# A change to a kernel

A Trainium2 kernel in raw Bass. Each change is traced through the code before it is run; then its result is given, and at the end why.

## The inputs

From the reference program:

~~~python
D_MODEL = 1024
BATCH = 1
SEQ = 256
DEPTH = 1
CTX_LEN = 256
GRID_W = 64
FOURIER_W = 512
FOURIER_GROUPS = 8
RWKV_W = D_MODEL - FOURIER_W
HEAD = 64
N_HEADS = RWKV_W // HEAD
N_DIR = 2
DECAY_RANK = 64
ICLR_RANK = 64
GATE_RANK = 128
D_FF = 2816
RWKV_PROJ_W = 3 * RWKV_W + N_DIR * DECAY_RANK + N_DIR * ICLR_RANK + GATE_RANK
PROJ_W = FOURIER_W + RWKV_PROJ_W
NORM_EPS = 1e-6
GN_EPS = 64e-5
KK_EPS = 1e-12
N_META = 16
Q_BLOCK = 128
EPS = 1e-6
A_HEADS = 8
A_HEAD_DIM = 64
A_QK_WIDTH = A_HEADS * 2 * A_HEAD_DIM
A_V_WIDTH = A_HEADS * 2 * A_HEAD_DIM
B_HEADS = 8
B_KV_HEADS = 2
B_GROUP = B_HEADS // B_KV_HEADS
B_HEAD_DIM = 128
B_Q_WIDTH = B_HEADS * B_HEAD_DIM
B_KV_WIDTH = B_KV_HEADS * B_HEAD_DIM
ROPE_THETA = 10000.0
SPLITS = (A_QK_WIDTH, A_QK_WIDTH, A_V_WIDTH, B_Q_WIDTH, B_KV_WIDTH, B_KV_WIDTH, D_MODEL, D_MODEL)
IN_WIDTH = sum(SPLITS)
N_EXPERTS = 16
EXPERT_FF = 512
CAPACITY_FACTOR = 2
_drawn_inputs = setup_inputs
def setup_inputs(seed=0):
    out = dict(first_inputs(seed))
    for name, value in second_inputs(seed + 1).items():
        if name != "x":
            out[name + "_2"] = value
    return out
def setup_inputs(seed=0):
    import zlib
    import numpy as np
    out = dict(_drawn_inputs(seed))
    spreads = {}
    factors = {'c_ctx': 2.788,
     'decay_w2': 8.0,
     'iclr_a2': 4.795,
     'k_k': 5.703,
     'k_a': 3.854,
     'gn_g': 5.808,
     'gn_b': 6.207,
     'fourier_g': 3.351,
     'ffn_conv_b': 4.426,
     'g_mix_2': 2.984,
     'lambda_q1_2': 8.0,
     'lambda_k1_2': 2.685,
     'g_subln_2': 4.588,
     'g_qnorm_2': 8.0,
     'g_knorm_2': 8.0,
     'g_ffn_2': 3.752}
    for name, (base, spread) in spreads.items():
        noise = np.random.default_rng([zlib.crc32(name.encode()), seed]).standard_normal(out[name].shape)
        drawn = base * np.exp(spread * noise) if base else spread * noise
        out[name] = jnp.asarray(drawn.astype(out[name].dtype))
    for name, factor in factors.items():
        out[name] = (out[name] * factor).astype(out[name].dtype)
    return out
~~~

## The kernel

This version passes the check below. Parts that the changes do not touch are left out, as marked.

~~~python
from contextlib import ExitStack
import math
import numpy as np
import concourse.bass as bass
from concourse import mybir
ALU = mybir.AluOpType
ACT = mybir.ActivationFunctionType
AX = mybir.AxisListType.X
F32 = mybir.dt.float32
P = 128
D = 1024
KD = D // P
# ... lines 13 to 29 left out
L = META + TX
QC = ((0, 128), (128, 128), (256, 16))
AH = 8
BH = 8
NE = 16
EFF = 512
# ... lines 36 to 42 stand in the diff
    return 384 if b == W_OUT - 1 else 512
def block_rows(b):
    return 6 if b in (W_DOWN + 2, W_DOWN + 5) else 8
def constant_tables():
    t = {}
    i = np.arange(P)
    t["ident"] = np.eye(P)
# ... lines 50 to 56 left out
        before = (a < b) if d == 0 else (a > b)
        after = (a > b) if d == 0 else (a < b)
# ... lines 59 to 75 left out
    tt = np.arange(TX)
# ... lines 77 to 106 left out
def placed(names_and_widths):
    at, out = 0, {}
# ... lines 109 to 128 left out
        self.tensor, self.at, self.end = tensor, start, end
    def take(self, *shape):
        n = int(np.prod(shape))
        v = self.tensor[:, self.at:self.at + n]
        self.at += n
        assert self.at <= self.end, (self.at, self.end)
        if len(shape) == 2:
            return v.rearrange("p (a b) -> p a b", a=shape[0])
        if len(shape) == 3:
            return v.rearrange("p (a b c) -> p a b c", a=shape[0], b=shape[1])
        if len(shape) == 4:
            return v.rearrange("p (a b c d) -> p a b c d", a=shape[0], b=shape[1], c=shape[2])
        return v
# ... lines 142 to 162 left out
def two_blocks(nc, dram, out):
    with ExitStack() as ctx:
        mem = ctx.enter_context(nc.sbuf_tensor("mem", [P, (nc.sbuf_usable_end - nc.sbuf_base) // 64 * 16 - 16], F32))
        ps = ctx.enter_context(nc.psum_tensor("ps", [P, 8, 512], F32))
        sems = {}
        def S(name):
            if name not in sems:
                sems[name] = ctx.enter_context(nc.semaphore(name))
            return sems[name]
        def bank(b):
            return ps[:, b, :]
        total = mem.shape[1]
        whole = Places(mem, 0, total)
        ring_at = whole.at
# ... lines 177 to 179 left out
        mod = whole.take(48, 2)
        coef1 = whole.take(KD, 2)
        coef2 = whole.take(KD)
        cond = whole.take(KD, 2)
        cond_act = whole.take(KD, 2)
# ... lines 185 to 188 left out
        arena = whole.at
# ... lines 190 to 192 left out
        def prm(name, i=0, n=1):
            return params[:, PARAM[name] + i:PARAM[name] + i + n]
        ident = cst("ident")
        m1 = Places(mem, arena, total)
        h = m1.take(KD, TB)
        squares = m1.take(KD, TB)
        r = m1.take(NJ, TX)
        k = m1.take(NJ, TB)
        v = m1.take(NJ, TB)
        kk = m1.take(NJ, TB)
        four = m1.take(NJ, TX)
        cum = m1.take(2, NJ, TB)
        wd = m1.take(TB)
        ad = m1.take(TB)
        gd = m1.take(TX)
        y = m1.take(2, NJ, TX)
# ... lines 209 to 214 stand in the diff
        at_cum = Places(mem, 16384 + arena, total)
        assert at_cum.at == arena + 2 * KD * TB + NJ * TX + 3 * NJ * TB + NJ * TX
        spectrum = at_cum.take(2, NJ, 2 * P)
        mod_rows = at_cum.take(2, 512)
        at_y = Places(mem, at_cum.at + 1024 + 512 + 512 + 256, total)
# ... lines 220 to 222 left out
        ms = Places(mem, ring_at, ring_at + RING * WBLK)
        KB = [ms.take(NJ, 2, C) for _ in range(2)]
        KR = [ms.take(NJ, 2, 2, C) for _ in range(2)]
        RB = [ms.take(NJ, 2, C) for _ in range(2)]
        EC = [ms.take(NJ, C) for _ in range(2)]
        EP = [ms.take(NJ, C) for _ in range(2)]
        EI = [ms.take(NJ, C) for _ in range(2)]
        GM = [ms.take(NJ, 2, 2, C) for _ in range(2)]
        VU = [ms.take(NJ, P) for _ in range(2)]
# ... lines 232 to 237 stand in the diff
        EW = [x.rearrange("p (j c) -> p j c", j=NJ) for x in (wd, ad)]
        mp = Places(mem, arena + 16384, total)
        rw = mp.take(NJ, TX)
        bonus = mp.take(NJ, TX)
        ysq = mp.take(NJ, TX)
# ... lines 243 to 258 left out
        lam4 = Places(mem, m2.at - 2 * L, total).take(4, 64)
        expert_at = m2.at
# ... lines 261 to 304 left out
        for n in range(W_IN):
            last_use[n] = ("mod_rows", n + 1)
        dense = {"proj": (W_IN, W_OUT), "wout": (W_OUT, W_UP), "up": (W_UP, W_DOWN), "proj2": (W_IN2, W_A),
                 "branch_a": (W_A, W_B), "branch_b": (W_B, W_OUT2), "wout2": (W_OUT2, W_END)}
# ... lines 309 to 313 left out
        for n in range(6):
            last_use[W_DOWN + n] = ("down_read", n + 1)
        use = {b: S("ring%d" % (b % RING)) for b in range(RING)}
        def load_block(sp, b, free=True):
            if b >= RING and free:
                sp.wait_ge(S(last_use[b - RING][0]), last_use[b - RING][1])
            n = block_rows(b) * block_columns(b)
            sp.dma_start(ring[b % RING][:, 0:n], dram["weights"][b, :, 0:n]).then_inc(use[b % RING], 16)
# ... lines 322 to 332 left out
        JOBS = {"tiles_made": ("gram0", "gram1", "removalsT", "removals", "keys_turned", "values_turned", "A2",
                               "A2T", "A4", "Q1", "Q2", "inverse8", "M",
                               "MT", "M2", "M2T", "R1", "M4", "R2",
                               "held", "R3", "removed", "state_made"),
                "kept_by_scalar": ("keys_kept", "values_kept", "A2_kept", "A2T_kept", "A4_kept", "inverse8_kept",
                               "M_kept", "MT_kept", "M2_kept", "M2T_kept", "M4_kept", "held_kept",
                               "removed_kept"),
                "kept_by_vector": ("gram0_kept", "gram1_kept", "A_kept", "Q0_kept", "Q1_kept", "Q2_kept",
                               "R1_kept", "R2_kept", "R3_kept")}
# ... lines 342 to 346 left out
        def free_bank(engine, name, n, banks=4):
# ... lines 348 to 354 left out
            else:
                engine.wait_ge(S("proj_taken"), j - 11)
        @block.sync
        def _(sp):
            sp.dma_start(cond, dram["cond"]).then_inc(S("cond_in"), 16)
            sp.dma_start(tokens, dram["tokens"]).then_inc(S("tokens_in"), 16)
# ... lines 361 to 366 stand in the diff
                load_block(sp, b, free=b >= W_OUT + RING)
            for s in range(6):
                if s < 4:
                    b = W_END - RING + (s - W_END % RING) % RING
                    sp.wait_ge(S(last_use[b][0]), last_use[b][1])
                else:
                    sp.wait_ge(S("gffn_norm"), KD)
                sp.dma_start(eslots[s], dram["experts"][s, :, :]).then_inc(S("eslot%d" % s), 16)
            with sp.Fori(1, NE // 2) as i:
                for s in range(6):
                    sp.wait_ge(S(("gate", "up_e", "down_e")[s // 2]), i * (2 if s >= 4 else 1))
                    sp.dma_start(eslots[s], dram["experts"][bass.ds(i * 6 + s, 1), :, :]
                                 .rearrange("o p n -> (o p) n")).then_inc(S("eslot%d" % s), 16)
            sp.wait_ge(S("out_ready"), KD)
            sp.dma_start(out, H[:, :, META:L]).then_inc(S("out_written"), 16)
            sp.wait_ge(S("out_written"), 16)
        @block.tensor
        def _(pe):
            mm = nc.tensor.matmul
            def norm_sums(name, sq, chunks, n, b):
                for c in range(chunks):
                    pe.wait_ge(S("norm_squares"), NORMS[name][1] + c + 1)
                    last = mm(bank(b)[:, 0:n], cst("ones"), sq[:, c, 0:n], start=c == 0, stop=c == chunks - 1)
                last.then_inc(S("norm_sums"), 1)
            def dense_product(name, rhs, n, wait_rhs=None, banks=4, width=None, wait_bank=None):
                b0, b1 = dense[name]
                j = 0
                for b in range(b0, b1):
                    have_block(pe, b)
                    w = block_view(b)
                    for c in range(block_columns(b) // P):
# ... lines 398 to 403 left out
                        for kc in range(KD):
                            if j == 0 and wait_rhs:
                                wait_rhs(kc)
                            last = mm(bank(j % banks)[:, 0:nn], w[:, kc, c * P:(c + 1) * P], rr(kc),
                                      start=kc == 0, stop=kc == KD - 1)
# ... lines 409 to 412 left out
            def turn_mod(n):
                pe.wait_ge(S("mod_rows_kept"), n + 1)
                for c in range(4):
                    i = 4 * n + c
                    last = nc.tensor.transpose(bank(2)[:, 2 * i:2 * i + 2], mod_rows[0:2, n % 2, c * P:(c + 1) * P],
                                               ident[0:2, 0:2])
                last.then_inc(S("mod_turned"), 1)
            pe.wait_ge(S("cond_act"), 1)
            for n in range(W_IN):
                have_block(pe, n)
                if n >= 2:
                    pe.wait_ge(S("mod_rows_kept"), n - 1)
                for kc in range(KD):
                    last = mm(bank(n % 2)[0:2, :], cond_act[:, kc, :], block_view(n)[:, kc, :],
                              start=kc == 0, stop=kc == KD - 1)
                last.then_inc(S("mod_rows"), 1)
                if n >= 1:
                    turn_mod(n - 1)
            turn_mod(W_IN - 1)
            pe.wait_ge(S("mod_kept"), 1)
            dense_product("proj", None, None,
                          wait_rhs=lambda kc: pe.wait_ge(S("h_ready"), 2 * (kc + 1)),
                          width=lambda j: ((TX, lambda kc: h[:, kc, TC:TB]) if j < 8 or j == 18
                                           else (TB, lambda kc: h[:, kc, :])),
# ... lines 437 to 440 left out
            for w, src in ((decay_w, wd), (iclr_w, ad)):
                for d in range(2):
                    for j in range(NJ):
                        if n >= 2:
                            pe.wait_ge(S("lora_taken"), n - 1)
                        mm(bank(4 + n % 2), w[d * 64:d * 64 + 64, j * P:(j + 1) * P], src[d * 64:d * 64 + 64, :],
# ... lines 447 to 449 left out
            for t in range(2):
                for jj in range(2):
# ... lines 452 to 454 left out
                    for q in range(2):
                        j = 2 * jj + q
                        last = mm(bank(6 + n % 2)[:, q * 256:q * 256 + 256], four[:, j, t * P:(t + 1) * P],
# ... lines 458 to 460 left out
            for jj in range(2):
                pe.wait_ge(S("spectrum_kept"), 4)
                for q in range(2):
                    j = 2 * jj + q
                    i = 0
                    for t in range(2):
                        for part, table in ((0, "tok_cos%d"), (1, "tok_sin%d")):
                            last = mm(bank(6 + jj)[:, q * 256:q * 256 + 256], spectrum[:, t, j, part * P:(part + 1) * P],
# ... lines 469 to 471 left out
            for j in range(NJ):
# ... lines 473 to 477 left out
                mm(bank(4), cst("headones"), kk_sq[:, j % 2, :], start=True, stop=True).then_inc(S("kk_sums"), 1)
            pe.wait_ge(S("mixed_kept"), 2)
            norm_sums("four", squares_f, NJ, TX, 6)
            pe.wait_ge(*norm_root("four"))
            pe.wait_ge(S("kk_root"), NJ)
# ... lines 483 to 488 stand in the diff
                flat = lambda x: x.rearrange("p h c -> p (h c)")
                def tiles(name, b, one, *waits):
                    for d in range(2):
                        for w in waits:
                            pe.wait_ge(*turn(w, s, d))
                        for j in range(NJ):
                            last = one(d, j, B(d, b)[:, j * P:(j + 1) * P])
# ... lines 496 to 501 stand in the diff
                            pe.wait_ge(S("keys_staged"), s * 16 + 8 * (d + 1))
                            pe.wait_ge(S("reads_staged"), 2 * at(d))
                            if outputs:
                                pe.wait_ge(S("outs_staged"), 2 * at(d) - 16)
                        for j in (2 * q, 2 * q + 1):
                            last = mm(B(d, q)[:, (j % 2) * 2 * P:(j % 2) * 2 * P + cols], flat(KB[d][:, j, :, :]),
                                      KR[d][:, j, :, :, :].rearrange("p a h c -> p (a h c)")[:, 0:cols],
                                      start=True, stop=True)
                        last.then_inc(turns_of("gram%d" % q), 1)
                tiles("removalsT", 2, lambda d, j, o: mm(o, flat(RB[d][:, j, :, :]), flat(KR[d][:, j, 0, :, :]),
                                                         start=True, stop=True))
                tiles("removals", 3, lambda d, j, o: mm(o, flat(KR[d][:, j, 0, :, :]), flat(RB[d][:, j, :, :]),
                                                        start=True, stop=True))
                tiles("keys_turned", 0, lambda d, j, o: nc.tensor.transpose(o, flat(KB[d][:, j, :, :]), ident),
                      "gram0_kept", "gram1_kept")
                tiles("values_turned", 1, lambda d, j, o: nc.tensor.transpose(o[0:64, :], V0[d][:, j, :], ident))
                tiles("A2", 2, product(B1, B2), "A_kept")
                tiles("A2T", 3, product(B2, B1))
                tiles("A4", 0, product(B4, B3), "A2_kept", "A2T_kept", "keys_kept")
                tiles("Q1", 1, product(B3, Q), "values_kept", "Q0_kept")
                tiles("Q2", 2, product(B1, Q), "A4_kept", "Q1_kept")
                tiles("inverse8", 3, lambda d, j, o: nc.tensor.transpose(o, Q[d][:, j, :], ident), "Q2_kept")
                tiles("M", 0, product(B5, B2), "inverse8_kept")
                tiles("MT", 1, product(B2, B5))
                tiles("M2", 2, product(B4, B3), "M_kept", "MT_kept")
                tiles("M2T", 3, product(B3, B4))
                tiles("R1", 0, product(B3, Q))
                tiles("M4", 1, product(B5, B1), "M2_kept", "M2T_kept")
                tiles("R2", 2, product(B1, Q), "R1_kept")
                for d in range(2):
                    for j in range(NJ):
                        for p in range(2):
                            o = B(d, 3)[64 * p:64 * p + 64, j * C:(j + 1) * C]
# ... lines 535 to 541 stand in the diff
                    for j in range(NJ):
                        for p in range(2):
# ... lines 544 to 549 stand in the diff
                        last = mm(B(d, 0)[:, j * P:(j + 1) * P], KBT[d][:, j, :], VU[d][:, j, :], start=True, stop=True)
                    last.then_inc(turns_of("state_made"), 1)
                    if outputs:
                        for j in range(NJ):
                            for p in range(2):
                                o = B(d, 3)[64 * p:64 * p + 64, j * C:(j + 1) * C]
# ... lines 556 to 568 stand in the diff
                   start=True, stop=True).then_inc(S("bonus_sums"), 1)
            pe.wait_ge(S("y_sum"), 1)
            for j in range(NJ):
                mm(bank(2 + j // 2)[:, (j % 2) * TX:(j % 2 + 1) * TX], cst("headones"), y[:, 0, j, :],
                   start=True, stop=True).then_inc(S("mean_sums"), 1)
            pe.wait_ge(S("gate_in"), 16)
            for j in range(NJ):
                mm(bank(4 + j // 2)[:, (j % 2) * TX:(j % 2 + 1) * TX], gate_w[:, j * P:(j + 1) * P], gd,
                   start=True, stop=True).then_inc(S("gates"), 1)
            pe.wait_ge(S("y_squares"), 1)
            for j in range(NJ):
                mm(bank(6 + j // 2)[:, (j % 2) * TX:(j % 2 + 1) * TX], cst("headones"), ysq[:, j, :],
                   start=True, stop=True).then_inc(S("var_sums"), 1)
            pe.wait_ge(S("rw_ready"), 1)
            dense_product("wout", lambda kc: four[:, kc, :] if kc < NJ else rw[:, kc - NJ, :], TX)
            norm_sums("norm2", sq2, KD, TX, 7)
            pe.wait_ge(S("wout_taken"), KD)
            dense_product("up", lambda kc: h2[:, kc, :], TX,
                          wait_rhs=lambda kc: pe.wait_ge(S("h2_ready"), kc + 1),
                          wait_bank=lambda e, j: e.wait_ge(S("ffn_taps"), 8 * (j + 1)))
            for half in range(2):
                for q in range(3):
                    b = W_DOWN + 3 * half + q
                    have_block(pe, b)
                    for c in range(4):
# ... lines 594 to 596 left out
                        for kc in range(block_rows(b)):
                            last = mm(bank(4 * half + c)[:, 0:TX], block_view(b)[:, kc, c * P:(c + 1) * P],
                                      g[:, 8 * q + kc, :], start=q == 0 and kc == 0,
                                      stop=q == 2 and kc == block_rows(b) - 1)
# ... lines 601 to 606 left out
            dense_product("proj2", lambda kc: u[:, kc, :], L,
                          wait_rhs=lambda kc: pe.wait_ge(S("gmix_norm"), kc + 1))
            pe.wait_ge(S("proj2_taken"), 52)
            n = 0
            for e in range(10):
# ... lines 612 to 614 left out
                for t, (t0, nt) in enumerate(QC):
                    last = nc.tensor.transpose(bank(n % 4)[0:nt, t * P:(t + 1) * P], src[:, t0:t0 + nt], ident)
                last.then_inc(S("V_turned"), 1)
                n += 1
            for e in range(10):
# ... lines 620 to 622 left out
                mm(bank(4)[:, 0:L], cst("ones"), sqq[e % 2], start=True, stop=True).then_inc(S("head_sums"), 1)
            for e in range(10):
# ... lines 625 to 628 left out
                mm(bank(5 + e % 2)[:, 0:L], cst2("rotate"), src, start=True, stop=True).then_inc(S("qk_turned"), 1)
# ... lines 630 to 678 left out
            for e in range(AH):
# ... lines 680 to 682 left out
                mm(bank(4)[:, 0:L], cst("ones"), sqq[e % 2], start=True, stop=True).then_inc(S("head_sums"), 1)
            pe.wait_ge(S("attended_kept"), 16)
            dense_product("branch_a", lambda kc: oa[:, kc, :], L,
                          wait_rhs=lambda kc: pe.wait_ge(S("oa_normed"), kc + 1))
            pe.wait_ge(S("branch_a_taken"), KD)
            dense_product("branch_b", lambda kc: ob[:, kc, :], L, wait_bank=lambda e, j: e.wait_ge(
# ... lines 689 to 776 left out
        def per_channel(cols, n, width):
            return bc(cols.rearrange("p (n o) -> p n o", o=1), P, n, width)
# ... lines 779 to 783 left out
        def _(act):
            A = nc.scalar.activation
            act.dma_start(params, dram["params"]).then_inc(S("params_in"), 16)
            act.dma_start(decay_w, dram["decay_w2"]).then_inc(S("lora_in"), 16)
            act.dma_start(iclr_w, dram["iclr_a2"]).then_inc(S("lora_in"), 16)
            act.dma_start(gate_w, dram["gate_g2"]).then_inc(S("gate_in"), 16)
# ... lines 790 to 797 left out
            A(cond_act, cond, ACT.Silu).then_inc(S("cond_act"), 1)
            act.wait_ge(S("tokens_in"), 16)
            norm("norm1", tokens, squares, KD, TB, 7, root, EPS)
            for n in range(W_IN):
                act.wait_ge(S("mod_rows"), n + 1)
                if n >= 2:
                    act.wait_ge(S("mod_turned"), n - 1)
                A(mod_rows[0:2, n % 2, :], bank(n % 2)[0:2, :], ACT.Copy).then_inc(S("mod_rows_kept"), 1)
            for c in range(KD):
                for half in range(2):
                    act.wait_ge(S("h_scaled"), 2 * c + half + 1)
                    x = h[:, c, half * TC:(half + 1) * TC]
                    A(x, x, ACT.Identity, bias=mod[:, c, 1 - half:2 - half]).then_inc(S("h_ready"), 1)
            for j in range(19):
                act.wait_ge(S("proj"), j + 1)
                b = bank(j % 4)
                if j < 4:
                    A(four[:, j, :], b[:, 0:TX], ACT.Copy).then_inc(S("proj_taken"), 1)
                elif j < 16:
                    dst = r[:, j - 4, :] if j < 8 else k[:, j - 8, :] if j < 12 else v[:, j - 12, :]
                    n = TX if j < 8 else TB
                    A(dst, b[:, 0:n], ACT.Copy, scale=prm("conv", 12 + j - 4)).then_inc(S("conv_mid"), 1)
                elif j == 16:
                    A(wd, b, ACT.Tanh).then_inc(S("proj_taken"), 1)
                elif j == 17:
                    A(ad, b, ACT.Copy).then_inc(S("proj_taken"), 1)
# ... lines 824 to 826 left out
            for dst, base in ((cum_before, "w0"), (iclr, "a0")):
                for d in range(2):
                    for j in range(NJ):
                        act.wait_ge(S("lora"), n + 1)
                        A(dst[:, d, j, :], bank(4 + n % 2), ACT.Sigmoid, bias=prm(base, NJ * d + j))\
                            .then_inc(S("lora_taken"), 1)
                        n += 1
            for n in range(4):
                act.wait_ge(S("spectrum"), n + 1)
                t, jj = n // 2, n % 2
                A(spectrum[:, t, 2 * jj:2 * jj + 2, :], bank(6 + n % 2).rearrange("p (q c) -> p q c", q=2), ACT.Copy)\
                    .then_inc(S("spectrum_kept"), 1)
            for jj in range(2):
                act.wait_ge(S("mixed"), jj + 1)
                A(four[:, 2 * jj:2 * jj + 2, :], bank(6 + jj).rearrange("p (q c) -> p q c", q=2), ACT.Copy)\
# ... lines 842 to 854 left out
            act.wait_ge(S("kk_recip"), NJ)
            norm("four", four, squares_f, NJ, TX, 6, root, EPS, width=FW)
            def steps(s, outputs):
                at = lambda d: 2 * s + d + 1
                for d in range(2):
                    t = token_at(s, d, outputs)
# ... lines 861 to 866 stand in the diff
                        for w in waits:
                            act.wait_ge(*turn(w, s, d))
                        A(dst[d], by_pair(4 * d + b, P), ACT.Copy, scale=scale).then_inc(turns_of(name + "_kept"), 1)
                for d in range(2):
                    act.wait_ge(*turn("keys_turned", s, d))
                    A(KBT[d], by_pair(4 * d, P), ACT.Copy, scale=cst("sign")).then_inc(turns_of("keys_kept"), 1)
                for d in range(2):
                    act.wait_ge(*turn("values_turned", s, d))
                    A(VU[d][0:64, :, :], by_pair(4 * d + 1, P)[0:64, :, :], ACT.Copy).then_inc(turns_of("values_kept"), 1)
# ... lines 876 to 878 left out
                keep("inverse8", 3, B2)
                keep("M", 0, B3)
                keep("MT", 1, B4)
                keep("M2", 2, B1)
                keep("M2T", 3, B5)
                keep("M4", 1, B2)
# ... lines 885 to 890 stand in the diff
                      ps[64:128, 4 * d + 1:4 * d + 3, 0:NJ * C].rearrange("p h (j c) -> p h j c", j=NJ), ACT.Copy).then_inc(turns_of("removed_kept"), 1)
                if outputs:
                    for d in range(2):
# ... lines 894 to 899 stand in the diff
                act.wait_ge(S("keys_staged"), 16 * s + 16)
            act.wait_ge(S("sums_before"), 2)
            with act.Fori(0, 4) as s:
                steps(s, False)
            with act.Fori(4, 8) as s:
# ... lines 905 to 910 left out
            for c in range(KD):
                act.wait_ge(S("h2_scaled"), c + 1)
                A(h2[:, c, :], h2[:, c, :], ACT.Identity, bias=mod[:, 24 + c, 0:1]).then_inc(S("h2_ready"), 1)
# ... lines 914 to 916 left out
            for j in range(2 * NG):
# ... lines 918 to 921 left out
                A(dst, bank(j % 4)[:, 0:TX], ACT.Identity, scale=prm("ffn_conv", 4 * 2 * NG + j),
                  bias=prm("ffn_b", j)).then_inc(S("ffn_mid"), 1)
# ... lines 924 to 928 left out
            for j in range(52):
# ... lines 930 to 933 left out
                A(dst, bank(j % 4)[:, 0:L], ACT.Sigmoid if j >= 36 else ACT.Copy).then_inc(S("proj2_taken"), 1)
# ... lines 935 to 962 left out
            def keep_weights(n):
                un = units[n]
                q0, nq = QC[un.tile]
                for m in range(un.maps):
# ... lines 967 to 974 left out
                    A(buf[0:16, 2, q0:q0 + nq], b[0:16, 2 * P:2 * P + nq], ACT.Copy).then_inc(S("weights_kept"), 1)
            def keep_attended(n):
                un = units[n]
                for m in range(un.maps):
# ... lines 979 to 981 left out
                    A(dst, bank(6 + hd % 2)[:, 0:L], ACT.Copy).then_inc(S("attended_kept"), 1)
# ... lines 983 to 995 left out
            for c in range(KD):
                act.wait_ge(S("u_turned"), c + 1)
                b = bank(1 + c % 2)
                A(utok[:, 0:2, c * P:(c + 1) * P], b[:, 0:2 * P].rearrange("p (t q) -> p t q", t=2), ACT.Copy)
                A(utok[0:16, 2, c * P:(c + 1) * P], b[0:16, 2 * P:3 * P], ACT.Copy).then_inc(S("utok_kept"), 1)
            for i in range(NE // 2):
                act.wait_ge(S("selT"), i + 1)
                act.wait_ge(S("places_turned"), 1)
                A(selT[:, i, :], bank(5 + i % 2)[:, 0:L], ACT.Copy).then_inc(S("selT_kept"), 1)
            def keep_gathered(i):
                for half in range(2):
                    act.wait_ge(S("gathered"), 2 * i + half + 1)
                    A(xsT[:, 4 * half:4 * half + 4, :], bank(half).rearrange("p (c s) -> p c s", c=4), ACT.Copy)\
                        .then_inc(S("xs_kept"), 1)
            def pair(i, more):
# ... lines 1011 to 1016 left out
                A(hidT, bank(2).rearrange("p (f s) -> p f s", f=4), ACT.Copy).then_inc(S("hidT"), 1)
                for half in range(2):
                    act.wait_ge(S("down_e"), 2 * i + half + 1)
                    A(yexp[:, half * 512:(half + 1) * 512], bank(4 + half), ACT.Copy).then_inc(S("y_e"), 1)
                act.wait_ge(S("hid"), i + 1)
            keep_gathered(0)
            with act.Fori(0, NE // 2 - 1) as i:
# ... lines 1024 to 1028 left out
        def _(dve):
            V_ = nc.vector
            tt, stt, ts = V_.tensor_tensor, V_.scalar_tensor_tensor, V_.tensor_scalar
            def apply_norm(name, src, dst, n, rt, rs, gain, done, chunks=KD):
# ... lines 1033 to 1035 left out
                for c in range(chunks):
                    stt(out=dst[:, c, :], in0=src[:, c, :], scalar=gain(c), in1=rs[:, 0:n], op0=ALU.mult,
                        op1=ALU.mult).then_inc(S(done), 1)
            dve.wait_ge(S("params_in"), 16)
            ts(ka_rest, prm("k_a", 0, NJ), -1.0, 1.0, ALU.mult, ALU.add)
            ts(ka_rest2, prm("k_a", 0, NJ), -2.0, 2.0, ALU.mult, ALU.add).then_inc(S("ka_rest"), 1)
# ... lines 1042 to 1054 stand in the diff
                for half in range(2):
                    t = slice(half * TC, (half + 1) * TC)
                    stt(out=h[:, c, t], in0=tokens[:, c, t], scalar=coef1[:, c, 1 - half:2 - half], in1=rstd[:, t],
                        op0=ALU.mult, op1=ALU.mult).then_inc(S("h_scaled"), 1)
            for q in range(12):
# ... lines 1060 to 1064 left out
                stt(out=dst[:, :, 1:TX], in0=src[:, :, 0:TX - 1], scalar=prm("conv", q), in1=dst[:, :, 1:TX],
                    op0=ALU.mult, op1=ALU.add).then_inc(S("conv_steps"), 1)
                dve.wait_ge(S("conv_steps"), 2 * q + 1)
                stt(out=dst[:, :, 0:TX - 1], in0=src[:, :, 1:TX], scalar=prm("conv", 24 + q), in1=dst[:, :, 0:TX - 1],
                    op0=ALU.mult, op1=ALU.add).then_inc(S("conv_steps"), 1)
            dve.wait_ge(S("conv_steps"), 24)
            for j in range(NJ):
                ts(kk[:, j, :], k[:, j, :], prm("k_k", j), None, ALU.mult).then_inc(S("kk_scaled"), 1)
# ... lines 1073 to 1080 left out
            apply_norm("four", four, four, TX, root, rstd, lambda c: prm("fourier_g", c), "four_norm", NJ)
            for d in range(2):
                dve.wait_ge(S("lora_taken"), 16)
                for j in range(NJ):
# ... lines 1085 to 1087 left out
                    last = V_.tensor_tensor_scan(o, keep, x, 0.0, ALU.mult, ALU.add)
# ... lines 1089 to 1096 left out
            def steps(s, outputs):
                at = lambda d: 2 * s + d + 1
                for d in range(2):
                    t = token_at(s, d, outputs)
                    dve.wait_ge(S("decays"), at(d))
# ... lines 1102 to 1104 left out
                    for p in range(2):
                        hp = slice(64 * p, 64 * p + 64)
                        tt(KR[d][hp, :, 0, p, :], kk[hp, :, bass.ds(t, C)], EP[d][hp, :, :], ALU.mult)\
                            .then_inc(S("reads_staged"), 1)
                        if outputs:
                            tt(KR[d][hp, :, 1, p, :], r[hp, :, bass.ds(t - TC, C)], EC[d][hp, :, :], ALU.mult)\
                                .then_inc(S("outs_staged"), 1)
                na = 2 if outputs else 1
# ... lines 1113 to 1119 left out
                for d in range(2):
                    dve.wait_ge(*turn("removalsT", s, d))
                    for dst, name, b in ((B1, "diagT%d", 2), (B5, "offT%d", 2), (B2, "diag%d", 3)):
# ... lines 1123 to 1127 left out
                for d in range(2):
                    dve.wait_ge(*turn("A_kept", s, d))
                    tt(Q[d], B1[d], bc(ident.rearrange("p (o c) -> p o c", o=1), P, NJ, P), ALU.add)\
                        .then_inc(turns_of("Q0_kept"), 1)
                before = "Q0_kept"
                for name, b in (("Q1", 1), ("Q2", 2), ("R1", 0), ("R2", 2), ("R3", 0)):
                    for d in range(2):
                        dve.wait_ge(*turn(name, s, d))
                        dve.wait_ge(*turn(before, s, d))
                        tt(Q[d], by_pair(4 * d + b, P), Q[d], ALU.add).then_inc(turns_of(name + "_kept"), 1)
                    before = name + "_kept"
                for d in range(2):
                    dve.wait_ge(*turn("state_made", s, d))
                    if outputs:
                        dve.wait_ge(S("y_made"), at(d) - 8)
                    tt(ST[d], by_pair(4 * d, P), ST[d], ALU.add).then_inc(S("state_kept"), 1)
                dve.wait_ge(S("state_kept"), 4 * s + 2)
                for d in range(2):
                    tt(ST[d], ST[d], EW[d], ALU.mult).then_inc(S("state_kept"), 1)
                dve.wait_ge(S("state_kept"), 4 * s + 4)
            with dve.Fori(0, 4) as s:
                steps(s, False)
            with dve.Fori(4, 8) as s:
                steps(s, True)
# ... lines 1152 to 1157 stand in the diff
                op1=ALU.add).then_inc(S("y_centred"), 1)
            dve.wait_ge(S("bonus_sums"), NJ)
            n(tt(bonus, four_chunks(0), v[:, :, TC:TB], ALU.mult))
            dve.wait_ge(S("var_root"), 1)
            n(V_.reciprocal(y[:, 1, :, :], y[:, 1, :, :]))
# ... lines 1163 to 1165 left out
            n(tt(y[:, 0, :, :], y[:, 0, :, :], per_channel(prm("gn_g", 0, NJ), NJ, TX), ALU.mult))
            n.wait(dve)
            n(tt(y[:, 0, :, :], y[:, 0, :, :], per_channel(prm("gn_b", 0, NJ), NJ, TX), ALU.add))
            n.wait(dve)
            n(tt(y[:, 0, :, :], y[:, 0, :, :], bonus, ALU.add))
# ... lines 1171 to 1173 left out
            for c in range(KD):
                dve.wait_ge(S("wout"), c + 1)
                stt(out=xres[:, c, :], in0=bank(c % 4)[:, 0:TX], scalar=mod[:, 16 + c, 0:1], in1=xres[:, c, :],
                    op0=ALU.mult, op1=ALU.add).then_inc(S("wout_taken"), 1)
            apply_norm("norm2", xres, h2, TX, root, rstd, lambda c: coef2[:, c:c + 1], "h2_scaled")
            n = Tally(S("ffn_taps"))
            for j in range(2 * NG):
# ... lines 1181 to 1183 left out
                for tap in range(9):
# ... lines 1185 to 1192 left out
                    n(stt(out=o, in0=src[:, r0 + dy:r1 + dy, c0 + dx:c1 + dx],
                          scalar=prm("ffn_conv", tap * 2 * NG + j), in1=o, op0=ALU.mult, op1=ALU.add))
            for c in range(KD):
# ... lines 1196 to 1200 left out
                stt(out=xres[:, c, :], in0=bank(4 * half + q)[:, 0:TX], scalar=mod[:, 40 + c, 0:1], in1=xres[:, c, :],
                    op0=ALU.mult, op1=ALU.add).then_inc(S("down_taken"), 1)
            apply_norm("final1", xres, H[:, :, META:L], TX, root, rstd, lambda c: prm("final_g", c), "H_ready")
            apply_norm("gmix", H, u, L, rt2, rs2, lambda c: prm("g_mix", c), "gmix_norm")
            n = Tally(S("lam_sums"))
            dve.wait_ge(S("lam_in"), 16)
            for q in range(2):
                n(V_.tensor_tensor_reduce(lam4[:, 2 * q, :], lam4[:, 2 * q, :], lam4[:, 2 * q + 1, :], 1.0, 0.0,
                                          ALU.mult, ALU.add, lam_s[:, q:q + 1]))
            ts(sub_gain, prm("subln"), 1.0 - LAM_INIT, None, ALU.mult).then_inc(S("sub_gain"), 1)
# ... lines 1211 to 1226 left out
            for e in range(10):
# ... lines 1228 to 1235 left out
                tt(qk(e), qk(e), sqq[e % 2], ALU.add).then_inc(S("qk_rotated"), 1)
# ... lines 1237 to 1245 left out
            def maxima_and_weights(n):
# ... lines 1247 to 1282 left out
                if old and old.diff:
                    weighed.wait(dve)
                    stt(out=e[0:oq, 0, :], in0=e[0:oq, 1, :], scalar=so[0:oq, 7:8], in1=e[0:oq, 0, :], op0=ALU.mult,
                        op1=ALU.add).then_inc(S("weights"), 1)
# ... lines 1287 to 1300 left out
            for j in range(KD):
                dve.wait_ge(S("wout2"), j + 1)
                tt(H[:, j, :], bank(j % 4)[:, 0:L], H[:, j, :], ALU.add).then_inc(S("wout2_taken"), 1)
# ... lines 1304 to 1371 left out
            def pair(i):
# ... lines 1373 to 1375 left out
                for c in range(KD):
                    dve.wait_ge(S("spread"), i * KD + c + 1)
                    tt(H[:, c, :], bank(6 + c % 2)[:, 0:L], H[:, c, :], ALU.add).then_inc(S("added"), 1)
# ... lines 1379 to 1383 left out
        def _(pool):
# ... lines 1385 to 1393 left out
            def steps(s, outputs):
                at = lambda d: 2 * s + d + 1
                n = Tally(S("keys_staged"), s * 16)
                for d in range(2):
                    t = token_at(s, d, outputs)
                    a = iclr[:, d, :, bass.ds(t, C)]
                    n(tt(T0[d], a, per_channel(prm("k_a", 0, NJ), NJ, C), ALU.mult))
                    n(tt(T1[d], a, kk[:, :, bass.ds(t, C)], ALU.mult))
                    n(G.tensor_copy(V0[d], v[:, :, bass.ds(t, C)]))
                    n.wait(pool)
                    n(tt(T0[d], T0[d], per_channel(ka_rest, NJ, C), ALU.add))
                    n.wait(pool)
                    n(tt(T0[d], T0[d], k[:, :, bass.ds(t, C)], ALU.mult))
                    n.wait(pool)
                    pool.wait_ge(S("decays"), at(d))
# ... lines 1409 to 1415 left out
            with pool.Fori(0, 4) as s:
                steps(s, False)
            with pool.Fori(4, 8) as s:
                steps(s, True)
            pool.wait_ge(S("state_kept"), 4 * 8)
            n = Tally(S("bonus_terms"))
            n(tt(t4, iclr[:, 0, :, TC:TB], iclr[:, 1, :, TC:TB], ALU.add))
            for other, op in ((per_channel(prm("k_a", 0, NJ), NJ, TX), ALU.mult),
                              (per_channel(ka_rest2, NJ, TX), ALU.add), (k[:, :, TC:TB], ALU.mult), (r, ALU.mult),
                              (per_channel(prm("r_k", 0, NJ), NJ, TX), ALU.mult)):
# ... lines 1426 to 1432 left out
            pool.dma_start(H[:, :, 0:META], dram["meta"]).then_inc(S("meta_in"), 16)
            pool.dma_start(late, dram["consts2"]).then_inc(S("consts2_in"), 16)
            pool.dma_start(lam4.rearrange("p a b -> p (a b)"), dram["lambdas"].to_broadcast([P, 256]))\
                .then_inc(S("lam_in"), 16)
            pool.wait_ge(S("branch_a"), 1)
            pool.dma_start(router, dram["router"]).then_inc(S("router_in"), 16)
def blocks_of(w, rows, columns):
    k, n = w.shape
    out = []
    for n0 in range(0, n, columns):
        for k0 in range(0, k, rows * P):
            part = w[k0:k0 + rows * P, n0:n0 + columns]
            r, c = part.shape[0] // P, part.shape[1]
            b = np.zeros((P, WBLK), w.dtype)
            b[:, :r * c] = part.reshape(r, P, c).transpose(1, 0, 2).reshape(P, r * c)
            out.append(b)
    return out
def by_channel(v):
    t, c = v.shape
    return np.ascontiguousarray(v.T.reshape(c // P, P, t).transpose(1, 0, 2))
def laid_out(i):
    i = {k: np.asarray(v) for k, v in i.items()}
    f = np.float32
    vec = lambda v: np.asarray(v).reshape(-1, P).T
    params = {
        "ada_b": i["ada_b"][0], "norm1_g": i["norm1_g"][0], "norm2_g": i["norm2_g"][0], "conv": i["rwkv_conv_w"][0],
        "w0": i["decay_w0"][0], "a0": i["iclr_a0"][0], "k_k": i["k_k"][0], "k_a": i["k_a"][0], "r_k": i["r_k"][0],
# ... lines 1460 to 1466 stand in the diff
    experts = []
    for e in range(0, NE, 2):
        experts += [blocks_of(i[n][0, e + k], r, c)[0] for n, r, c in
                    (("w_gate_2", 8, 512), ("w_up_2", 8, 512), ("w_down_2", 4, 1024)) for k in range(2)]
    table = constant_tables()
    return {
        "consts": np.ascontiguousarray(np.concatenate([table[n] for n in CONST], axis=1).astype(f)),
        "consts2": np.ascontiguousarray(np.concatenate([table[n] for n in CONST2], axis=1).astype(f)),
        "params": np.ascontiguousarray(np.concatenate([vec(params[n]) for n in PARAM], axis=1)),
        "cond": np.ascontiguousarray(np.stack([vec(i["c"][0]), vec(i["c_ctx"])], axis=2)),
# ... lines 1477 to 1482 stand in the diff
        "gate_g2": np.ascontiguousarray(i["gate_g2"][0]),
        "router": np.ascontiguousarray(i["w_router_2"][0].reshape(KD, P, NE).transpose(1, 0, 2)),
        "lambdas": np.concatenate([i[n] for n in ("lambda_q1_2", "lambda_k1_2", "lambda_q2_2", "lambda_k2_2")],
                                  axis=1),
    }
def kernel(**inputs):
# ... lines 1489 to 1492 left out
    dram = {k: nc.dram_tensor(k, v.shape, mybir.dt.from_np(v.dtype), kind="ExternalInput").ap()
            for k, v in arrays.items()}
    out = nc.dram_tensor("out", (P, KD, TX), F32, kind="ExternalOutput").ap()
    two_blocks(nc, dram, out)
    r = run_bass_kernel_spmd(nc, [arrays], core_ids=[0])
    got = r.results[0]["out"]
    return np.ascontiguousarray(got.transpose(2, 1, 0).reshape(1, TX, D))
~~~

## The check

Each version is built for the chip and then run in the instruction-level simulator with its race detector on. The run must end, and the outputs must be finite and agree with the reference within bounds. A version can fail by a data race, a semaphore race, a deadlock, NaN or inf, wrong values, a read of memory that it has not written, or a refusal by the build. The simulator fills memory that was never written with NaN and refuses most reads of bytes that still belong to an earlier tile. The race detector takes semaphore waits and drains, with what follows from them, as order. Queue order serves between TensorE's matmuls and transposes, except in the row-tile case below; on another engine it does not order a compute instruction's write after an earlier compute instruction's read, whatever the distance. It also counts as data races, when nothing orders them, two engines on one PSUM bank and 32-partition quadrant, reads included; two matmuls from different row tiles of one tiling mode into one bank and quadrant; and two Pool instructions in which different Q7 cores both read or both write the same 16 partitions, the cores being counted from each operand's start partition. A wait on an engine's compute instruction covers its earlier compute instructions. Most reads of SBUF or PSUM bytes last written under another tensor's name are refused, padding included.

## Change 1, to the kernel above

~~~diff
--- before.py
+++ after.py
@@ -36,7 +36,8 @@
 CAP = 2 * L // NE
 SLOTS = 64
 LAM_INIT = 0.8 - 0.6
-W_ADA, W_IN, W_OUT, W_UP, W_DOWN, W_IN2, W_A, W_B, W_OUT2, W_END = 0, 12, 17, 19, 30, 36, 49, 51, 53, 55
+W_ADA, W_IN, W_OUT, W_UP, W_DOWN, W_IN2, W_A, W_B, W_OUT2, W_END = 0, 4, 9, 11, 22, 28, 41, 43, 45, 47
+PIECE = 256
 RING = 4
 WBLK = 4096
 def block_columns(b):
@@ -209,6 +210,7 @@
         root = m1.take(TB)
         rstd = m1.take(TB)
         gate_w = m1.take(RW)
+        late_ada = m1.take(KD, PIECE)
         at_h = Places(mem, arena, total)
         cum_before = at_h.take(2, NJ, TB)
         iclr = at_h.take(2, NJ, TB)
@@ -232,6 +234,7 @@
         KBT = [ms.take(NJ, P) for _ in range(2)]
         Q = [ms.take(NJ, P) for _ in range(2)]
         B1, B2, B3, B4, B5 = ([ms.take(NJ, P) for _ in range(2)] for _ in range(5))
+        late_rows = ms.take(2, PIECE)
         spare = [tokens[:, i, 0:TC].rearrange("p (j c) -> p j c", j=NJ) for i in range(KD)]
         V0, X, T0, T1 = spare[0:2], spare[2:4], spare[4:6], spare[6:8]
         ST = [x.rearrange("p (j c) -> p j c", j=NJ) for x in (root, rstd)]
@@ -361,6 +364,12 @@
             sp.dma_start(consts, dram["consts"]).then_inc(S("consts_in"), 16)
             for b in range(0, W_OUT):
                 load_block(sp, b)
+            with sp.Fori(0, 8) as s:
+                for piece in range(2):
+                    sp.wait_ge(S("mod_rows"), 2 * s + (W_IN + piece))
+                    sp.dma_start(late_ada.rearrange("p k c -> p (k c)"),
+                                 dram["late_ada"][bass.ds(2 * s + piece, 1), :, :].rearrange("o p n -> (o p) n"))\
+                        .then_inc(S("late_ada_in"), 16)
             sp.wait_ge(S("state_kept"), 4 * 8)
             sp.wait_ge(S("y_kept"), 2 * 4)
             for b in range(W_OUT, W_END):
@@ -483,6 +492,19 @@
             pe.wait_ge(S("state_zeroed"), 6)
             def B(d, i):
                 return bank(4 * d + i)
+            def late_piece(s, piece):
+                pe.wait_ge(S("late_ada_in"), 32 * s + 16 * (piece + 1))
+                pe.wait_ge(S("mod_rows_kept"), 2 * s + (W_IN + piece))
+                for kc in range(KD):
+                    last = mm(bank(7)[0:2, 256:256 + PIECE], cond_act[:, kc, :], late_ada[:, kc, :],
+                              start=kc == 0, stop=kc == KD - 1)
+                last.then_inc(S("mod_rows"), 1)
+            def turn_piece(s, piece):
+                for c in range(2):
+                    at = 256 + 4 * piece + 2 * c
+                    last = nc.tensor.transpose(bank(3)[:, at:at + 2], late_rows[0:2, piece, c * P:(c + 1) * P],
+                                               ident[0:2, 0:2])
+                last.then_inc(S("mod_turned"), 1)
             def steps(s, outputs):
                 at = lambda d: 2 * s + d + 1
                 cols = 2 * P if outputs else P
@@ -496,6 +518,11 @@
                         last.then_inc(turns_of(name), 1)
                 def product(lhs, rhs):
                     return lambda d, j, o: mm(o, lhs[d][:, j, :], rhs[d][:, j, :], start=True, stop=True)
+                late_piece(s, 0)
+                pe.wait_ge(S("mod_kept"), s + 1)
+                pe.wait_ge(S("state_kept"), 4 * s)
+                if outputs:
+                    pe.wait_ge(S("y_kept"), at(1) - 10)
                 for q in range(2):
                     for d in range(2):
                         if q == 0:
@@ -535,7 +562,10 @@
                             mm(o, KR[d][:, j, 0, p, :], ST[d][:, j, p * C:(p + 1) * C], start=True, stop=False)
                             last = mm(o, GM[d][:, j, 0, p, :], VU[d][:, j, p * C:(p + 1) * C], start=False, stop=True)
                     last.then_inc(turns_of("held"), 1)
+                pe.wait_ge(S("mod_rows_kept"), 2 * s + (W_IN + 1))
                 tiles("R3", 0, product(B2, Q), "M4_kept", "R2_kept")
+                turn_piece(s, 0)
+                late_piece(s, 1)
                 for d in range(2):
                     pe.wait_ge(*turn("R3_kept", s, d))
                     pe.wait_ge(*turn("held_kept", s, d))
@@ -544,6 +574,7 @@
                             last = mm(B(d, 1 + p)[64:128, j * C:(j + 1) * C], Q[d][:, j, p * C:(p + 1) * C],
                                       X[d][:, j, :], start=True, stop=True)
                     last.then_inc(turns_of("removed"), 1)
+                pe.wait_ge(S("mod_rows_kept"), 2 * s + (W_IN + 2))
                 for d in range(2):
                     pe.wait_ge(*turn("removed_kept", s, d))
                     for j in range(NJ):
@@ -556,13 +587,14 @@
                                 mm(o, VU[d][:, j, p * C:(p + 1) * C], GM[d][:, j, 1, p, :], start=True, stop=False)
                                 last = mm(o, ST[d][:, j, p * C:(p + 1) * C], KR[d][:, j, 1, p, :], start=False, stop=True)
                         last.then_inc(S("y_made"), 1)
-                pe.wait_ge(S("state_kept"), 4 * s + 4)
-                if outputs:
-                    pe.wait_ge(S("y_kept"), at(1) - 8)
+                turn_piece(s, 1)
             with pe.Fori(0, 4) as s:
                 steps(s, False)
             with pe.Fori(4, 8) as s:
                 steps(s, True)
+            pe.wait_ge(S("state_kept"), 4 * 8)
+            pe.wait_ge(S("y_kept"), 8)
+            pe.wait_ge(S("mod_kept"), 9)
             for j in range(NJ):
                 pe.wait_ge(S("bonus_terms"), 6)
                 mm(bank(j // 2)[:, (j % 2) * TX:(j % 2 + 1) * TX], cst("headones"), t4[:, j, :],
@@ -861,6 +893,11 @@
                     A(EC[d], cum[:, d, :, bass.ds(t, C)], ACT.Exp, scale=-LOG_DECAY)
                     A(EP[d], cum_before[:, d, :, bass.ds(t, C)], ACT.Exp, scale=-LOG_DECAY)
                     A(EI[d], cum[:, d, :, bass.ds(t, C)], ACT.Exp, scale=LOG_DECAY).then_inc(S("decays"), 1)
+                def keep_piece(piece):
+                    act.wait_ge(S("mod_rows"), 2 * s + (W_IN + piece + 1))
+                    act.wait_ge(S("mod_turned"), 2 * s + W_IN)
+                    A(late_rows[0:2, piece, :], bank(7)[0:2, 256:256 + PIECE], ACT.Copy).then_inc(S("mod_rows_kept"), 1)
+                keep_piece(0)
                 def keep(name, b, dst, *waits, scale=1.0):
                     for d in range(2):
                         act.wait_ge(*turn(name, s, d))
@@ -885,6 +922,7 @@
                 for d in range(2):
                     act.wait_ge(*turn("held", s, d))
                     A(X[d], by_pair(4 * d + 3, C), ACT.Copy).then_inc(turns_of("held_kept"), 1)
+                keep_piece(1)
                 for d in range(2):
                     act.wait_ge(*turn("removed", s, d))
                     A(VU[d][64:128, :, :].rearrange("p j (h c) -> p h j c", h=2),
@@ -894,6 +932,9 @@
                         act.wait_ge(S("y_made"), at(d) - 8)
                         t = s * C - TC if d == 0 else s * -C + (TB - C)
                         A(y[:, d, :, bass.ds(t, C)], by_pair(4 * d + 3, C), ACT.Copy).then_inc(S("y_kept"), 1)
+                act.wait_ge(S("mod_turned"), 2 * s + (W_IN + 2))
+                A(mod[:, bass.ds(4 * s + 16, 4), :], bank(3)[:, 256:264].rearrange("p (n o) -> p n o", o=2), ACT.Copy)\
+                    .then_inc(S("mod_kept"), 1)
                 act.wait_ge(S("reads_staged"), 4 * s + 4)
                 if outputs:
                     act.wait_ge(S("outs_staged"), 4 * s - 12)
@@ -1042,13 +1083,11 @@
             dve.wait_ge(*norm_root("norm1"))
             V_.reciprocal(rstd, root).then_inc(S("norm_recips"), 1)
             dve.wait_ge(S("mod_turned"), W_IN)
-            tt(mod, bank(2)[:, 0:96].rearrange("p (n o) -> p n o", o=2), per_channel(prm("ada_b", 0, 48), 48, 2),
+            tt(mod[:, 0:16, :], bank(2)[:, 0:32].rearrange("p (n o) -> p n o", o=2), per_channel(prm("ada_b", 0, 16), 16, 2),
                ALU.add).then_inc(S("mod_kept"), 1)
             dve.wait_ge(S("mod_kept"), 1)
             stt(out=coef1, in0=mod[:, 8:16, :], scalar=1.0, in1=per_channel(prm("norm1_g", 0, KD), KD, 2),
-                op0=ALU.add, op1=ALU.mult)
-            stt(out=coef2, in0=mod[:, 32:40, 0], scalar=1.0, in1=prm("norm2_g", 0, KD), op0=ALU.add,
-                op1=ALU.mult).then_inc(S("coefs"), 1)
+                op0=ALU.add, op1=ALU.mult).then_inc(S("coefs"), 1)
             dve.wait_ge(S("coefs"), 1)
             dve.wait_ge(S("norm_recips"), 1)
             for c in range(KD):
@@ -1152,6 +1191,12 @@
             n = Tally(S("mix_steps"))
             dve.wait_ge(S("y_kept"), 8)
             tt(y[:, 0, :, :], y[:, 0, :, :], y[:, 1, :, :], ALU.add).then_inc(S("y_sum"), 1)
+            dve.wait_ge(S("mod_kept"), 9)
+            tt(mod[:, 16:48, :], mod[:, 16:48, :], per_channel(prm("ada_b", 16, 32), 32, 2), ALU.add)\
+                .then_inc(S("coefs"), 1)
+            dve.wait_ge(S("coefs"), 2)
+            stt(out=coef2, in0=mod[:, 32:40, 0], scalar=1.0, in1=prm("norm2_g", 0, KD), op0=ALU.add,
+                op1=ALU.mult).then_inc(S("coefs"), 1)
             dve.wait_ge(S("mean_sums"), NJ)
             dve.wait_ge(S("y_sum"), 1)
             stt(out=y[:, 0, :, :], in0=four_chunks(2), scalar=-1.0 / HEAD, in1=y[:, 0, :, :], op0=ALU.mult,
@@ -1460,7 +1505,8 @@
         "gn_g": i["gn_g"][0], "gn_b": i["gn_b"][0], "fourier_g": i["fourier_g"][0], "ffn_conv": i["ffn_conv_w"][0],
         "ffn_b": i["ffn_conv_b"][0], "final_g": i["final_g"], "g_mix": i["g_mix_2"][0], "subln": i["g_subln_2"][0],
         "qnorm": i["g_qnorm_2"][0], "knorm": i["g_knorm_2"][0], "g_ffn": i["g_ffn_2"][0], "g_final": i["g_final_2"]}
-    blocks = (blocks_of(i["ada_w"][0], 8, 512) + blocks_of(i["w_in"][0], 8, 512) + blocks_of(i["w_out"][0], 8, 512)
+    early = W_IN * 512
+    blocks = (blocks_of(i["ada_w"][0][:, :early], 8, 512) + blocks_of(i["w_in"][0], 8, 512) + blocks_of(i["w_out"][0], 8, 512)
               + blocks_of(i["ffn_w_up"][0], 8, 512) + blocks_of(i["ffn_w_down"][0], 8, 512)
               + blocks_of(i["w_in_2"][0], 8, 512) + blocks_of(i["w_branch_a_2"][0], 8, 512)
               + blocks_of(i["w_branch_b_2"][0], 8, 512) + blocks_of(i["w_out_2"][0], 8, 512))
@@ -1477,6 +1523,8 @@
         "tokens": np.concatenate([by_channel(i["ctx"][0]), by_channel(i["x"][0])], axis=2),
         "meta": by_channel(i["meta_tokens_2"]),
         "weights": np.stack(blocks),
+        "late_ada": np.ascontiguousarray(i["ada_w"][0][:, early:].reshape(KD, P, -1, PIECE).transpose(2, 1, 0, 3)
+                                         .reshape(-1, P, KD * PIECE)),
         "experts": np.stack(experts),
         "decay_w2": np.ascontiguousarray(i["decay_w2"][0].reshape(P, RW)),
         "iclr_a2": np.ascontiguousarray(i["iclr_a2"][0].reshape(P, RW)),
~~~

### Trace

1. The hunks, in diff order.
 - W_IN falls from 12 to 4, and every later block index falls by 8. PIECE=256.
 - `late_ada` (8×256 floats) is taken in `m1` after `gate_w`.
 - `late_rows` (2×256) is taken at the end of `ms`, over the weight ring.
 - SP gains a loop of 16 loads on `late_ada_in`, gated by `mod_rows`.
 - PE gains `late_piece` (bank 7, columns 256:512) and `turn_piece` (bank 3, columns 256:264). They are called at the top of a step, after R3 and at its end. The end-of-step waits on `state_kept` and `y_kept` move to after `late_piece(s, 0)` and after the loops.
 - ACT gains `keep_piece` twice per step and a copy of bank 3 into `mod[:, 4s+16:4s+20]`.
 - DVE adds the bias to `mod[:, 0:16]` early and to `mod[:, 16:48]` late; `coef2` moves late.
 - The host splits `ada_w` and adds `late_ada`.

2. Indices. 17%4 = 9%4 = 1 and 55%4 = 47%4 = 3, so slot numbers and the eslot formula are unchanged. Blocks 0..3 carry 4×512 = 2048 ada columns, which are mod chunks 0..15. The late part is 4096 columns, 16 pieces of 256. Two pieces per step fill four chunks: 16..19 at s=0, 44..47 at s=7. On the host, `reshape(KD, P, -1, PIECE).transpose(2, 1, 0, 3)` gives piece, partition, kc, column, which matches `late_ada[:, kc, :]`. This agrees.

3. Space of `ms`, with NJ=4, C=64, P=128: KB 1024, KR 2048, RB 1024, EC, EP and EI 1536, GM 2048, VU 1024, KBT 1024, Q 1024, B1..B5 5120, which sums to 15872. `late_rows` adds 512, making 16384 = 4×4096, and the assert allows equality. For `late_ada` the total of `whole` cannot be formed, because lines 177 to 179 and 185 to 188 are left out.

4. SP loop and semaphore counts. At s=0 piece 0 waits `mod_rows` 4, which the early loop supplies. Piece 1 waits 5, from `late_piece(0, 0)`. At s=7 piece 1 waits 19. PE waits `late_ada_in` 16, 32, ..., 256. Each load waits for the previous piece's last matmul, so only one load is in flight and the buffer is free. The chain SP, PE, ACT advances, with no cycle in it: `late_piece(s, 1)` waits `mod_rows_kept` 2s+4, which was already met, and `keep_piece(1)` waits `mod_rows` 2s+6, from that same piece.

5. Is `mod_kept` sound? DVE raises it to 1, and ACT raises it once per step. PE waits s+1 at the top of a step, so bank 3's column group is drained before the next step's writes. DVE waits 9 after the loop. ACT writes `mod` chunks 16 and up, while DVE's first bias add covers 0:16 only. This closes.

6. Bank 3 after R3. The held products write `B(d, 3)`, that is banks 3 and 7, on all partitions. ACT then reads them with `A(X[d], by_pair(4 * d + 3, C), ACT.Copy)` and increments `held_kept`. In PE order, held is followed by `pe.wait_ge(S("mod_rows_kept"), 2 * s + (W_IN + 1))`, then `tiles("R3", ..., "M4_kept", "R2_kept")`, `turn_piece(s, 0)` and `late_piece(s, 1)`. Only after those come `R3_kept` and `held_kept`.
 Question: does any wait before `turn_piece(s, 0)` cover ACT's read of bank 3? At s=0 `mod_rows_kept` 5 comes from `keep_piece(0)`, issued near the start of ACT's step. `M4_kept` comes from `keep("M4", 1, B2)`, which stands ahead of the held copies in ACT's code. `R2_kept` is a DVE increment after R2, and the DVE lines make it wait on R2 and `R1_kept`, not on held. None is after the held copies.
 So the transposes into `bank(3)[:, 256:260]`, all 128 partitions, can run while ACT reads bank 3, columns 0:256. The PSUM page of the Trainium skill says that TensorE writing and ScalarE reading one bank and quadrant collide even at disjoint columns. The check counts that pair as a data race. This is met on the first trip.

7. Bank 7 in the same place. `late_piece(s, 1)` writes `bank(7)[0:2, 256:512]`, quadrant 0. Its waits are `late_ada_in` 32s+32 and `mod_rows_kept` 2s+4; neither covers ACT's held copy for d=1, which reads bank 7. The same fault appears again in quadrant 0.

8. End of a step with outputs. PE increments `y_made`, then runs `turn_piece(s, 1)` into bank 3, while ACT's `A(y[:, d, ...], by_pair(4 * d + 3, C), ...)` for d=0 reads bank 3 after `y_made`. Between them PE has only waits of `removed_kept` and `mod_rows_kept`, both raised before the y copy. At s=5, `late_piece(5, 0)` writes bank 7 ahead of the wait `y_kept >= at(1) - 10` = 2, because that wait stands after it. `mod_rows_kept` 14 comes from `keep_piece(1)` at s=4, again before the y copy. Both are unordered.

9. Ring reuse after the loop. SP waits `state_kept` 32 and `y_kept` 8, then loads blocks 9..12 with `free=False`, so no further wait. Those fill all four slots, and `late_rows` occupies the ring's last 512 floats. `turn_piece(7, 1)` reads `late_rows[0:2, 1, ...]` after the last `y_made`, and no SP wait follows it. The load and that read have no order between them either, in SBUF this time.

10. Remaining operands. In `keep_piece` ACT reads PSUM and writes SBUF partitions 0:2; the transposes take `late_rows[0:2]` with a 2×2 identity, the same form as `turn_mod`. `late_rows` is written by `keep_piece` before each transpose, and `mod_rows_kept` 2s+5 and 2s+6 order that. The late DVE add waits `coefs` 2 before forming `coef2`. No illegal operand or unwritten read shows here.

11. Weighing. The semaphore values advance and the arithmetic indexes the right chunks, so a hang or wrong values from logic is unlikely. The unordered PE writes to banks 3 and 7 against ACT's held copies appear already at s=0 and need no particular schedule for an order-based detector. The y copies and the ring loads repeat the fault later. The forecast is a data race, first as a PSUM bank conflict.

Verdict before the run: it fails with a data race (chance of passing: 4 in 100).

### Result

The version failed with a data race.

~~~text
PsumBankConflict: PSUM bank conflict (core 0): PE WRITE(ps) and the earlier Activation READ(ps) both use PSUM bank 7, partitions 0-31, and nothing orders them: the earlier instruction is Activation instruction #95 and engine PE is only synchronized with Activation instructions through #94.
Prior Instruction I-4091 : ACT Activation wait:S[mod_turned]>=R[Activation_tmp_4088] out=[dt.float32@mem_set+15872:[[53200, 2], [1, 256]]] in=[dt.float32@ps_set+3840:[[4096, 2], [1, 256]], 0, 1, 0] func=ActivationFunctionType.Copy  update:S[mod_rows_kept]++1
Current Instruction I-653 :  PE Matmult out=[dt.float32@ps_set+3584:[[4096, 128], [1, 128]]] in=[dt.float32@mem_set+3584:[[53200, 128], [1, 128]], dt.float32@mem_set+2048:[[53200, 128], [1, 128]]] start_tensor_calc=True stop_tensor_calc=True tile_size=(128, 128) tile_position=(0, 0) 
~~~

## Trying a fix

The PE write at ps+3584 is bank 7, columns 0:128; its operands mem+3584 and +2048 are RB[1] and KR[1], so it is `removals` for d=1. The ACT read at ps+3840, into late_rows at +15872, is `keep_piece(0)`. Change 1 puts `late_piece(s, 0)` before the tiles, but its `mod_rows_kept` wait for 2s+5 stands only before R3. That wait must precede `removals`. The same slip stands where steps 6, 7, 8 and 9 place it: pieces in banks 3 and 7 need `held_kept`, and the first piece needs the previous `y_kept`. Moving `turn_piece(s, 1)` ahead of the state and y products puts it before ACT's y copies and orders its `late_rows` read before SP's ring loads.

~~~diff
--- before.py
+++ after.py
@@ -519,9 +519,9 @@
                 def product(lhs, rhs):
                     return lambda d, j, o: mm(o, lhs[d][:, j, :], rhs[d][:, j, :], start=True, stop=True)
+                if outputs:
+                    pe.wait_ge(S("y_kept"), at(1) - 10)
                 late_piece(s, 0)
                 pe.wait_ge(S("mod_kept"), s + 1)
                 pe.wait_ge(S("state_kept"), 4 * s)
-                if outputs:
-                    pe.wait_ge(S("y_kept"), at(1) - 10)
                 for q in range(2):
                     for d in range(2):
@@ -538,4 +538,5 @@
                 tiles("removalsT", 2, lambda d, j, o: mm(o, flat(RB[d][:, j, :, :]), flat(KR[d][:, j, 0, :, :]),
                                                          start=True, stop=True))
+                pe.wait_ge(S("mod_rows_kept"), 2 * s + (W_IN + 1))
                 tiles("removals", 3, lambda d, j, o: mm(o, flat(KR[d][:, j, 0, :, :]), flat(RB[d][:, j, :, :]),
                                                         start=True, stop=True))
@@ -563,6 +564,6 @@
                             last = mm(o, GM[d][:, j, 0, p, :], VU[d][:, j, p * C:(p + 1) * C], start=False, stop=True)
                     last.then_inc(turns_of("held"), 1)
-                pe.wait_ge(S("mod_rows_kept"), 2 * s + (W_IN + 1))
                 tiles("R3", 0, product(B2, Q), "M4_kept", "R2_kept")
+                pe.wait_ge(*turn("held_kept", s, 1))
                 turn_piece(s, 0)
                 late_piece(s, 1)
@@ -576,4 +577,5 @@
                     last.then_inc(turns_of("removed"), 1)
                 pe.wait_ge(S("mod_rows_kept"), 2 * s + (W_IN + 2))
+                turn_piece(s, 1)
                 for d in range(2):
                     pe.wait_ge(*turn("removed_kept", s, d))
@@ -588,5 +590,4 @@
                                 last = mm(o, ST[d][:, j, p * C:(p + 1) * C], KR[d][:, j, 1, p, :], start=False, stop=True)
                         last.then_inc(S("y_made"), 1)
-                turn_piece(s, 1)
             with pe.Fori(0, 4) as s:
                 steps(s, False)
~~~

Each PE write to bank 3 or 7 now follows a wait that covers ACT's last read there, and y_kept 8 implies that the last transpose is done. No count changes, and ACT reaches every awaited increment without needing what PE holds back, so no cycle appears. The y products write only columns 0:256, so the turned columns 256:264 survive. The remaining risk is a later user of late_ada's space or of the new semaphores in left-out lines; a pass is likely. Chance of passing: 83 in 100.

The patched version passed the check.

The pass confirms that the five hunks together leave no unordered pair that the check reports; the patched version was not run on a chip, and no hunk was tested alone. It cures the fault: every piece stays. In the output steps `late_piece(s, 0)` has to follow ACT's previous y copy for d=1, which reads bank 7, so that order is needed. The patch also holds `turn_piece(s, 0)` for `held_kept` of d=1, where its own bank 3 needs only d=0; `late_piece(s, 1)` needs d=1.

## Why change 1 failed

The rule is in the check's text and in the Trainium skill's PSUM page, which reports `PSUM_COLLISION` for a TensorE write against a ScalarE read even at disjoint columns. Before the change, the printed ACT lines had no copy out of bank 7 before `removals` in a step, and the last one of the step before was covered by the end-of-step `y_kept` wait in the steps with outputs and by the `held_kept` wait in the others. A run on a chip would be harmed if the two overlap in time (not run).

The trace in hindsight. Right kind of fault, but another pair is reported: steps 6 and 11 blame "ACT's held copies", whereas `removals` meets `keep_piece(0)` earlier in the same step. Step 6 quoted the late wait without asking which bank 7 write precedes it.

Steps 4 and 7 misread `late_piece(s, 1)`: "`mod_rows_kept` 2s+4" is 2s+5, since `W_IN + piece` is 5. Step 8 puts `mod_rows_kept` between `y_made` and the transposes; it stands before that loop.

The message's 15872 confirms step 3's sum. The pairs of steps 6 to 9 hold by the printed code, though no run reported them. The patched version orders them too.

To carry over. When a change parks a small result in unused columns of a PSUM bank, list every access by another engine to that bank in the same quadrants, in this step and the next. Check that waits order each one against the write of the result and that every later TensorE write follows a wait covering the reader's copy. A wait before the next use of those columns is not enough.
